# A change to a kernel

A Trainium2 kernel in raw Bass. Each change is traced through the code before it is run; then its result is given, and at the end why.

## The inputs

From the reference program:

~~~python
D_MODEL = 1024
BATCH = 1
SEQ = 1024
DEPTH = 1
DEC_BATCH = 1
DEC_SEQ = 512
PAST_LEN = 128
HEAD_DIM = 64
NA_HEADS = 8
WG_HEADS = 8
WG_KV_HEADS = 2
WG_GROUP = WG_HEADS // WG_KV_HEADS
NA_WIDTH = NA_HEADS * HEAD_DIM
WG_WIDTH = WG_HEADS * HEAD_DIM
WG_KV_WIDTH = WG_KV_HEADS * HEAD_DIM
MIX_WIDTH = NA_WIDTH + WG_WIDTH
IN_WIDTH = 3 * NA_WIDTH + WG_WIDTH + 2 * WG_KV_WIDTH
D_FF = -(-8 * D_MODEL // (3 * 256)) * 256
GRID_W = 64
NA_WIN_ROWS = 8
NA_WIN_COLS = 16
N_META = 16
WINDOW = 128
BLOCK = 128
T5_BUCKETS = 32
T5_MAX_DIST = 128
EPS = 1e-6
NEG_INF = -1e30
SPLITS = (NA_WIDTH, 2 * NA_WIDTH, 3 * NA_WIDTH, 3 * NA_WIDTH + WG_WIDTH,
          3 * NA_WIDTH + WG_WIDTH + WG_KV_WIDTH)
kernel_name = "hybrid_na_swa_encoder"
_drawn_inputs = setup_inputs
def setup_inputs(seed: int = 0) -> dict:
    key = jax.random.key(seed)
    ks = jax.random.split(key, 20)
    f32 = jnp.float32
    def nrm(k, shape, scale):
        return jax.random.normal(k, shape, f32) * scale
    def gain(k, shape):
        return 1.0 + 0.02 * jax.random.normal(k, shape, f32)
    return {
        "x_prompt": nrm(ks[0], (BATCH, SEQ, D_MODEL), 1.0),
        "x_sample": nrm(ks[1], (DEC_BATCH, DEC_SEQ, D_MODEL), 1.0),
        "meta_tokens": nrm(ks[2], (N_META, D_MODEL), 1.0),
        "t5_table": nrm(ks[3], (T5_BUCKETS, WG_HEADS), 0.1),
        "norm1_g": gain(ks[4], (DEPTH, D_MODEL)),
        "w_in": nrm(ks[5], (DEPTH, D_MODEL, IN_WIDTH), D_MODEL ** -0.5),
        "qn_a_g": gain(ks[6], (DEPTH, HEAD_DIM)),
        "kn_a_g": gain(ks[7], (DEPTH, HEAD_DIM)),
        "rpb_a": nrm(ks[8], (DEPTH, NA_HEADS, 2 * NA_WIN_ROWS - 1, 2 * NA_WIN_COLS - 1), 0.1),
        "qn_b_g": gain(ks[9], (DEPTH, HEAD_DIM)),
        "kn_b_g": gain(ks[10], (DEPTH, HEAD_DIM)),
        "sink_b": nrm(ks[11], (DEPTH, WG_HEADS), 0.5),
        "outn_a_g": gain(ks[12], (DEPTH, NA_WIDTH)),
        "outn_b_g": gain(ks[13], (DEPTH, WG_WIDTH)),
        "w_out": nrm(ks[14], (DEPTH, MIX_WIDTH, D_MODEL), MIX_WIDTH ** -0.5),
        "norm2_g": gain(ks[15], (DEPTH, D_MODEL)),
        "w_gate": nrm(ks[16], (DEPTH, D_MODEL, D_FF), D_MODEL ** -0.5),
        "w_up": nrm(ks[17], (DEPTH, D_MODEL, D_FF), D_MODEL ** -0.5),
        "w_down": nrm(ks[18], (DEPTH, D_FF, D_MODEL), D_FF ** -0.5),
    }
def setup_inputs(seed=0):
    import zlib
    import numpy as np
    out = dict(_drawn_inputs(seed))
    spreads = {}
    factors = {'qn_a_g': 4.822,
     'kn_a_g': 5.285,
     'qn_b_g': 4.968,
     'kn_b_g': 4.933,
     'sink_b': 8.0,
     'outn_a_g': 15.765,
     'outn_b_g': 15.586,
     'norm2_g': 5.117,
     't5_table': 3.443,
     'rpb_a': 3.094}
    for name, (base, spread) in spreads.items():
        noise = np.random.default_rng([zlib.crc32(name.encode()), seed]).standard_normal(out[name].shape)
        drawn = base * np.exp(spread * noise) if base else spread * noise
        out[name] = __import__('jax').numpy.asarray(drawn.astype(out[name].dtype))
    for name, factor in factors.items():
        out[name] = (out[name] * factor).astype(out[name].dtype)
    return out
~~~

## The kernel

This version passes the check below. Parts that the changes do not touch are left out, as marked.

~~~python
from contextlib import ExitStack
import numpy as np
import concourse.bass as bass
from concourse import mybir
F32 = mybir.dt.float32
F32R = mybir.dt.float32r
ALU = mybir.AluOpType
ACT = mybir.ActivationFunctionType
P = 128
D = 1024
KT = D // P
SEG = 512
NSEG = 3
NA = 8
HD = 64
META = 16
# ... lines 17 to 46 left out
def hybrid_encoder_layer(nc, x_prompt, x_sample, meta_tokens, t5_table, norm1_g, w_in, qn_a_g, kn_a_g,
# ... lines 48 to 53 left out
    def at(name, shape, dtype, offset):
        size = 4
        for s in shape[1:]:
            size *= s
        assert offset % 32 == 0 and BASE + offset + size <= END, (name, offset, size)
        return nc.alloc_sbuf_tensor_at(name, list(shape), dtype, offset=BASE + offset)
    class Region:
        def __init__(self, offset):
            self.offset = offset
        def __call__(self, name, shape, dtype=F32):
            t = at(name, shape, dtype, self.offset)
# ... lines 65 to 70 left out
    ident = r("ident", [P, P])
# ... lines 72 to 83 left out
    qm = r("qm", [P, NSEG, KT, SEG])
    qm_at = [small + g * KT * SEG * 4 for g in range(NSEG)]
    spare = at("spare", [P, SLOTS, 2 * SEG], F32, r.offset)
# ... lines 87 to 113 left out
    raw = [s(f"raw{i}", [P, SEG + META]) for i in range(2)]
# ... lines 115 to 133 left out
    sq_kv = at("sq_kv", [P, SEG], F32, s.offset)
# ... lines 135 to 145 left out
    rt_kv = at("rt_kv", [P, SEG], F32, s.offset)
# ... lines 147 to 152 left out
    assert v_at + 3 * 10240 <= s.offset and s.offset + 2 * D * 4 <= v_at + 4 * 10240
    wo_early = [at(f"wo_early{k}", [P, D], F32, (early_at if k < 2 else s.offset) + k % 2 * D * 4)
                for k in range(4)]
    xn = [s(f"xn{i}", [P, D]) for i in range(2)]
    g2 = s("g2", [P, D])
    junk2 = s("junk2", [P, D])
    osq = s("osq", [P, KT, P])
    osum = [s(f"osum{i}", [P, 2, P]) for i in range(2)]
    y_at = END - BASE - 12 * D * 4
    y_at -= y_at % 32
    assert s.offset <= y_at
    y = at("y", [P, 12, D], F32, y_at)
    raw_at = y_at - KT * 2 * P * 4
    assert s.offset <= raw_at
    graw = at("graw", [P, KT, 2 * P], F32, raw_at)
# ... lines 168 to 171 left out
    dl1_at = s.offset
# ... lines 173 to 176 left out
    uraw = s("uraw", [P, KT, 2 * P])
    t_at = s.offset
    act_f = s("act_f", [P, 2, SEG])
    acth, actl = s("acth", [P, 2, SEG], F32R), s("actl", [P, 2, SEG], F32R)
    e1, u2, u5 = (s(n, [P, 2 * P]) for n in ("e1", "u2", "u5"))
# ... lines 182 to 188 stand in the diff
    table_a = nc.dram_tensor("table_a", [2, 3, NA, P, WIN], F32, kind="Internal").ap()
    table_b = nc.dram_tensor("table_b", [3, NA, P, KEYS], F32, kind="Internal").ap()
    y_dram = nc.dram_tensor("y_dram", [8, P, D], F32, kind="Internal").ap()
    rt_dram = nc.dram_tensor("rt_dram", [16, 16, P], F32, kind="Internal").ap()
    ht_dram = nc.dram_tensor("ht_dram", [P, KT, SEG], F32, kind="Internal").ap()
    with ExitStack() as ctx:
        bank = [ctx.enter_context(nc.psum_tensor(f"bank{i}", [P, 512], F32)) for i in range(8)]
        def sem(name):
            return ctx.enter_context(nc.semaphore(name))
# ... lines 198 to 289 left out
        mix_add = sem("mix_add")
# ... lines 291 to 293 left out
        turned2_out = sem("turned2_out")
# ... lines 295 to 297 left out
        turned2 = sem("turned2")
# ... lines 299 to 306 left out
        act_lo = sem("act_lo")
        y_add = sem("y_add")
        y_spilled = [sem(f"y_spilled{i}") for i in range(4)]
        y_again = [sem(f"y_again{t}") for t in range(4)]
        stored = [sem(f"stored{t}") for t in range(4)]
        s_done = sem("s_done")
# ... lines 313 to 319 left out
        prod = sem("prod")
# ... lines 321 to 323 left out
        def wait(eng, s, v):
            if not isinstance(v, int) or v > 0:
                eng.wait_ge(s, v)
        def waits_apart(eng, *waits):
            for s, v in waits:
                wait(eng, s, v)
# ... lines 330 to 548 left out
        PASS = NF // 2
# ... lines 550 to 557 left out
        X, Y, Z, W = (bank[i][:, 0:2 * P] for i in (0, 1, 2, 3))
# ... lines 559 to 561 left out
        S_NEEDED = {1: 4, 2: 3, 4: 2, 5: 4}
        ST_POOL = (0, 3, 4, 5, 6)
        T_NEEDED = {1: 4, 2: 4, 4: 6, 6: 8}
        def quarters(raw):
            return {(i, j): raw[:, 4 * j:4 * j + 4, P * i:P * i + P] for i in range(2) for j in range(2)}
# ... lines 567 to 584 left out
        def _(sp):
# ... lines 586 to 614 left out
            def lay_out_a0(c):
                R, W = GEO["prompt"]
# ... lines 617 to 646 left out
            with nc.allow_non_contiguous_dma("bias rows of 31 and per-head gains"):
                sp.dma_start(ident[:, :], c_ident).then_inc(ident_in, 16)
# ... lines 649 to 673 left out
                for q, seq in enumerate(("prompt", "sample")):
                    R, W = GEO[seq]
# ... lines 676 to 700 left out
            def bias_load(h):
                H = Head(h)
                head = H.p * 2 + H.hh
                if H.group == "A":
                    if h % 16 == 0:
                        sp.wait_ge(table_a_out[h // 16], 16 * H.cols)
                    else:
                        wait(sp, bias_ready, max(H.rows_free, h // 16 * 16))
# ... lines 709 to 735 left out
            def lay_out_a1(c):
                R, W = GEO["sample"]
# ... lines 738 to 789 left out
            def ffn_load(raw, cols, s_in, c):
                sp.dma_start(raw[:, :, :], cols[:, :, bass.ds(c * 2 * P, 2 * P)]).then_inc(s_in, 16)
# ... lines 792 to 804 left out
            def ffn_cycle(c, g, q):
                last = q == PASS - 1 and g == NSEG - 1
# ... lines 807 to 819 left out
                if q == 0 and g == 0:
                    sp.wait_ge(turned2, 24)
                    for i in (2, 3):
                        sp.wait_ge(y_spilled[i], 32)
# ... lines 824 to 837 left out
            for t in range(4, 12):
                sp.wait_ge(mix_add, 2 * t + 2)
                sp.dma_start(y_dram[t - 4], y[:, t, :]).then_inc(y_spilled[(t - 4) // 2], 16)
                if t == 7:
                    sp.wait_ge(y_spilled[0], 32)
# ... lines 843 to 846 left out
            for t in range(4):
                sp.wait_ge(stored[t], 16 * NSEG)
        @blk.gpsimd
        def _(pool):
# ... lines 851 to 897 left out
            def meta_values(h):
                H = Head(h)
                wait(pool, o_done, H.bd_free // GROUP)
                for j, src in enumerate((vmh, vml)):
# ... lines 902 to 916 left out
            def keep_meta(g):
                pool.wait_ge(expd, GROUP * g + GROUP)
                wait(pool, m_turned, g - 1)
# ... lines 920 to 922 left out
            def attention(seq):
# ... lines 924 to 933 left out
                for h in range(first, end):
# ... lines 935 to 946 left out
                    if first < h < end - ahead:
                        pool.wait_ge(bias_ready, h + ahead + 1)
                        wait(pool, meta_kept, H.first // GROUP + 1 if H.nt > GROUP else 0)
# ... lines 950 to 978 left out
            def standing_low(n, raw, i):
                pool.wait_ge(st_hi, n * 7 + i + 1)
                pool.tensor_tensor(stl[:, i, :, :], standing(raw, i), f32(sth[:, i, :, :]), ALU.subtract
                                   ).then_inc(st_lo_pool, 1)
# ... lines 983 to 986 left out
            def ffn_cycle(c, g, q):
                if q != 0 or g:
                    down_low(c - 1)
                for i in ST_POOL:
                    standing_low(c * 2 + 1, uraw, i)
                if q != PASS - 1 or g != NSEG - 1:
                    for i in ST_POOL:
                        standing_low(c * 2 + 2, graw, i)
            for i in ST_POOL:
                if i == 5:
                    pool.wait_ge(turned2, 22)
                standing_low(0, graw, i)
            cycles(pool, ffn_cycle)
            down_low(LAST - 1)
        @blk.scalar
        def _(act):
            def norm_root(m, rows, x):
                wait(act, ss_done, m)
# ... lines 1005 to 1008 left out
            def norm():
                tiles = norm_tiles()
                def evac(m, rows, c0):
                    for b in range(2):
                        act.wait_ge(turned, 2 * m + b + 1)
                        src = bank[2 * (m % 2) + b][:, 0:4 * rows].rearrange("p (k c) -> p k c", c=rows)
# ... lines 1015 to 1040 left out
            def take_out(g, H):
# ... lines 1042 to 1049 left out
                elif g:
                    act.wait_ge(*((normed, 13 * g) if slot == 0 else (v_turned, 5 * g)))
                if is_normed(H):
                    sq = squares(g, kind)[0]
                    for u0, w, b, _ in us:
                        act.activation(raw[slot][:, u0:u0 + w], b[:, 0:w], ACT.Copy)
# ... lines 1056 to 1060 left out
                for j, (_, _, b, _) in enumerate(us):
                    src, dst = b[:, 0:n], raw[1][:, j * n:(j + 1) * n]
                    if kind == "kv":
                        W, rows = (16 if g == 2 else 8), n // GRID
                        src = src.rearrange("p (r t c) -> p t r c", r=rows, c=W)
                        dst = raw[1][:, 0:SEG].rearrange("p (t r c) -> p t r c", r=8, c=W)
# ... lines 1067 to 1074 left out
            def root(g, H):
# ... lines 1076 to 1078 left out
                if kind == "q":
                    if H >= 2:
                        act.wait_ge(normed, normed_of(g, H - 2))
                    elif g:
                        wait(act, k_lo, 5 * g)
                else:
                    wait(act, k_lo, value_of(g, H) - 1)
# ... lines 1086 to 1089 left out
            def value_high(g, H):
# ... lines 1091 to 1094 left out
                if g == 0:
                    op = act.activation(vmh[:, (value_of(g, H) - 1) * P:value_of(g, H) * P], bank[5][:, 0:P],
# ... lines 1097 to 1166 left out
            def raise_p(n):
# ... lines 1168 to 1170 left out
                wait(act, pv_done, n // 2 - RING + 1)
                act.activation(turned_to(pth, n), bank[2 + n % 2][:, 0:k * P].rearrange("p (k c) -> p k c", c=P),
                               ACT.Copy).then_inc(p_hi, 1)
            def raise_meta(g):
                act.wait_ge(m_turned, g + 1)
                act.wait_ge(p_turned, min(GROUP * g + 6, 128 if g < 32 else 192))
                wait(act, o_done, g - 1)
                act.activation(pmhl[0:64, g % 2, :], bank[3][0:64, WIN:WIN + P], ACT.Copy).then_inc(m_hi, 1)
# ... lines 1179 to 1194 left out
            def attention(seq):
# ... lines 1196 to 1198 left out
                for n in range(n0, n1 + 8):
# ... lines 1200 to 1207 left out
                    if pair is not None:
# ... lines 1209 to 1211 left out
                        wait(act, rt_stored, 16 * pair)
                        act.activation(rt_sb[0:rows, :], bank[2][0:rows, WIN:WIN + P], ACT.Copy
# ... lines 1214 to 1249 left out
            def group_root(i, slot, first=False):
                act.wait_ge(o_ss, i * 2 + slot + 1)
                if not first:
                    act.wait_ge(mix_add, (i - 1) * 4 + slot * 2 + 2)
                act.activation(group_rms[slot][:, :], bank[6][:, 0:2], ACT.Sqrt, bias=eps[:, :], scale=2.0 / D
# ... lines 1255 to 1258 left out
            def mix_ss(i, slot, first=False):
                tile_ = i * 2 + slot
                act.wait_ge(mix_add, i * 4 + slot * 2 + 2)
                if not first:
                    act.wait_ge(y_root, tile_)
                act.activation(junk2[:, :], y[:, bass.ds(tile_, 1), :].rearrange("p o c -> p (o c)"), ACT.Square,
                               accum_out=ssq[:, bass.ds(tile_, 1)]).then_inc(y_ss, 1)
                act.wait_ge(y_ss, tile_ + 1)
                act.activation(rms[:, bass.ds(tile_, 1)], ssq[:, bass.ds(tile_, 1)], ACT.Sqrt, bias=eps[:, :],
                               scale=1.0 / D).then_inc(y_root, 1)
            def mix_out(i, slot):
                for b in range(2):
                    act.wait_ge(turned2, i * 4 + slot * 2 + b + 1)
                    act.activation(mix_tile(i, slot)[:, 4 * b:4 * b + 4, :],
                                   bank[4 + b][:, :].rearrange("p (k c) -> p k c", c=P), ACT.Copy
                                   ).then_inc(turned2_out, 1)
# ... lines 1275 to 1283 left out
            for slot in range(2):
                mix_split(1, slot)
                mix_group(1, slot)
                mix_ss(0, slot, slot == 0)
            act.wait_ge(o_scaled, 16)
            with act.Fori(2, 5) as i:
                for slot in range(2):
                    mix_split(i, slot)
                    mix_group(i, slot)
                    mix_ss(i - 1, slot)
                    mix_out(i - 2, slot)
            for slot in range(2):
                mix_split(5, slot)
                if slot == 0:
                    mix_group(5, 0)
                else:
                    group_square(5, 1)
                mix_ss(4, slot)
                mix_out(3, slot)
            group_root(5, 1)
            def standing_high(n, raw, i):
                if i in S_NEEDED:
                    act.wait_ge(s_done, n * 4 + S_NEEDED[i])
                wait(act, prod, n * 7 + i - 6)
                act.activation(sth[:, i, :, :], standing(raw, i), ACT.Copy).then_inc(st_hi, 1)
            def moving_high(g, i):
                if i in T_NEEDED:
                    act.wait_ge(t_done, 8 * g + T_NEEDED[i])
                wait(act, prod, 14 * PASS * g + i - 6)
                act.activation(mvh[:, i, :, :], moving(g, i), ACT.Copy).then_inc(mv_hi, 1)
            def block21(n, raw, s_in, c):
                act.wait_ge(s_in, (c + 1) * 16)
                wait(act, st_lo_dve, n * 2)
                act.activation(A21_OR_S2, quarters(raw)[1, 0], ACT.Copy).then_inc(a21_out, 1)
            def down_high(c):
                act.wait_ge(down_in, (c + 1) * 32)
                wait(act, down_mm, c * 8)
                for j in range(2):
                    act.activation(dh[j][:, :], draw[j][:, :], ACT.Copy).then_inc(down_hi, 1)
            def first_product(n):
                act.wait_ge(prod, n * 7 + 1)
                wait(act, comb, n * 5 - 4)
                act.activation(e1[:, :], X, ACT.Copy).then_inc(e_done, 1)
            def silu(at_, src, s, v):
                act.wait_ge(s, v)
                act.activation(hidden(*at_), src, ACT.Silu).then_inc(silu_done, 1)
            def act_high(c):
                wait(act, down_mm, c * 8)
                for j in range(2):
                    act.wait_ge(m_done, c * 4 + 3 + j)
                    act.activation(acth[:, j, :], act_f[:, j, :], ACT.Copy).then_inc(act_hi, 1)
            def ffn_cycle(c, g, q):
                gate_n, up_n = c * 2, c * 2 + 1
                last = q == PASS - 1 and g == NSEG - 1
                def up_high(i):
                    standing_high(up_n, uraw, i)
                def gate_high(i):
                    if not last:
                        standing_high(c * 2 + 2, graw, i)
                    if q == PASS - 1 and not last:
                        moving_high(g + 1, i)
                if q != 0 or g:
                    block21(up_n, uraw, up_in, c)
# ... lines 1347 to 1356 stand in the diff
                    silu(at_, hidden(*at_), comb, gate_n * 5 + 3 + i)
                if last:
                    down_high(c)
                else:
                    block21(c * 2 + 2, graw, gate_in, c + 1)
# ... lines 1362 to 1385 stand in the diff
        @blk.vector
        def _(dve):
            dve.memset(eps[:, :], EPS).then_inc(eps_ready, 1)
            dve.memset(ones[:, :], 1.0)
            dve.memset(kmeta[:, :, META:MK].bitcast(F32), 0.0)
            def line_sums():
# ... lines 1392 to 1394 left out
                for k, c0 in enumerate(range(0, LEN_T5, 512)):
                    n = min(512, LEN_T5 - c0)
                    dve.wait_ge(line_mm, k + 1)
                    op = dve.tensor_tensor(line_b[:, c0:c0 + n], bank[5 + k][0:NA, 0:n], band[:, c0:c0 + n], ALU.add)
# ... lines 1399 to 1405 left out
            def norm():
                tiles = norm_tiles()
                def evac(m, rows, c0):
                    for b in range(2):
                        dve.wait_ge(turned_hi, 2 * m + b + 1)
                        src = bank[2 * (m % 2) + b][:, 0:4 * rows].rearrange("p (k c) -> p k c", c=rows)
# ... lines 1412 to 1421 left out
            def first_queries(seq):
                first = HEADS_OF[seq][0]
                for i, q in enumerate(qs[seq]):
# ... lines 1425 to 1430 left out
            def divide(g, H):
                kind, i, slot = half_step(H)
                raw_, rt = raw[slot], squares(g, kind)[1][slot]
# ... lines 1434 to 1448 left out
            def value_low(g, H):
# ... lines 1450 to 1454 left out
                if g == 0:
                    op = dve.tensor_tensor(vml[:, (v - 1) * P:v * P], bank[5][:, 0:P],
# ... lines 1457 to 1473 left out
            def project(g):
                for H in range(18):
# ... lines 1476 to 1481 left out
                    elif g == 1:
# ... lines 1483 to 1488 left out
                    elif H >= 2 and half_step(H - 2)[0] != "q" and H % 2 == 0:
                        key_low(g, H - 2)
                    elif g == 1 and H == 0:
# ... lines 1492 to 1502 left out
            def last_keys(g, k):
# ... lines 1504 to 1512 left out
                op = dve.scalar_tensor_tensor(out=rt_kv[:, c], in0=raw[0][:, c], scalar=gains[:, 3:4],
# ... lines 1514 to 1522 left out
            def highest(n):
# ... lines 1524 to 1528 left out
                if n % GROUP == 0:
                    wait(dve, p_turned, n - GROUP)
                    wait(dve, meta_kept, n // GROUP - 1)
                dve.wait_ge(scored, n + 1)
                dve.tensor_tensor_reduce(logit[:, n % (2 * GROUP), 0:w], bank[n % 2][:, 0:w], H.bias_of(t),
                                         -1.0, 3e38, ALU.add, ALU.min, negm[:, h % 2, t:t + 1]).then_inc(maxed, 1)
            def lower_p(n):
# ... lines 1536 to 1538 left out
                dve.tensor_tensor(turned_to(ptl, n), bank[2 + n % 2][:, 0:k * P].rearrange("p (k c) -> p k c", c=P),
                                  f32(turned_to(pth, n)), ALU.subtract).then_inc(p_lo, 1)
            def keep_meta(g):
                dve.wait_ge(expd, GROUP * g + GROUP)
                wait(dve, m_turned, g - 1)
# ... lines 1544 to 1546 left out
            def lower_meta(g):
# ... lines 1548 to 1550 left out
                dve.tensor_tensor(pm[64:P, :], bank[3][0:64, WIN:WIN + P], f32(pm[0:64, :]), ALU.subtract
# ... lines 1552 to 1558 left out
            def attention(seq):
# ... lines 1560 to 1570 left out
                for n in range(n0, n1 + 9):
# ... lines 1572 to 1586 left out
                    if n0 <= n - 2 < n1:
                        lower_p(n - 2)
                        h, t = where(n - 2)
                        if t == Head(h).nt - 1:
                            dve.wait_ge(expd, n - 1)
                            wait(dve, rt_turned, h // 2)
# ... lines 1593 to 1609 left out
            project(2)
            attention("sample")
            for k in range(KT):
                dve.wait_ge(wo_hi, k + 1)
                dve.scalar_tensor_tensor(out=wol[:, k, :], in0=wo_raw(k), scalar=out_gain[:, k:k + 1],
                                         in1=f32(woh[:, k, :]), op0=ALU.mult, op1=ALU.subtract).then_inc(wo_lo, 1)
            def normed2(i, slot, first):
                tile_ = i * 2 + slot
                dve.wait_ge(y_root, tile_ + 1)
                r_ = rms[:, bass.ds(tile_, 1)]
                dve.reciprocal(r_, r_).then_inc(y_inv, 1)
                dve.wait_ge(y_inv, tile_ + 1)
                if not first:
                    dve.wait_ge(turned2, tile_ * 2 - 2)
                dve.scalar_tensor_tensor(out=xn[slot][:, :],
                                         in0=y[:, bass.ds(tile_, 1), :].rearrange("p o c -> p (o c)"),
                                         scalar=r_, in1=g2[:, :], op0=ALU.mult, op1=ALU.mult).then_inc(xn2_done, 1)
            def group_sums(i, slot):
                dve.wait_ge(o_sq, i * 2 + slot + 1)
                dve.tensor_reduce(osum[slot][:, :, :], osq[:, :, :].rearrange("p (g k) c -> p g c k", g=2),
                                  mybir.AxisListType.X, ALU.add).then_inc(o_sum, 1)
# ... lines 1631 to 1634 left out
            def mix_adds(i, slot, half):
# ... lines 1636 to 1638 left out
                for group in range(2):
                    if group:
                        dve.wait_ge(mix_part, i * 4 + slot * 2 + half + 1)
                    op = dve.scalar_tensor_tensor(
                        out=yt, in0=bank[2 * half + group][:, :],
                        scalar=group_rms[slot][:, group:group + 1], in1=yt, op0=ALU.mult, op1=ALU.add)
                    op.then_inc(mix_add if group else mix_part, 1)
            def mixed(i, before):
                for slot in range(2):
# ... lines 1648 to 1654 left out
                    if before is not None:
                        normed2(before, slot, isinstance(before, int))
            mixed(0, None)
            mixed(1, 0)
            for part in (1, 2):
# ... lines 1660 to 1675 stand in the diff
                                  ).then_inc(st_lo_dve, 1)
            def token_sum(g, n):
                i, piece = n // 2, slice(n % 2 * 2, n % 2 * 2 + 2)
                t = [t_[:, piece, :] for t_ in tsum[g]]
                if i in (1, 3):
                    dve.wait_ge(t_done, 8 * g + n - 1)
                a = quarter(g, *((0, 1), (1, 1), (1, 1), (1, 0))[i])[:, piece, :]
                b = (quarter(g, 0, 0)[:, piece, :], t[0], quarter(g, 0, 1)[:, piece, :], t[1])[i]
                dve.tensor_tensor(t[i], a, b, ALU.subtract).then_inc(t_done, 1)
            def moving_low(g, i):
                dve.wait_ge(mv_hi, 7 * g + i + 1)
                dve.tensor_tensor(mvl[:, i, :, :], moving(g, i), f32(mvh[:, i, :, :]), ALU.subtract
                                  ).then_inc(mv_lo, 1)
            def first_sums(n):
                dve.wait_ge(prod, n * 7 + 2)
                dve.wait_ge(e_done, n + 1)
                dve.tensor_tensor(u2[:, :], Y, e1[:, :], ALU.add).then_inc(comb, 1)
                dve.wait_ge(prod, n * 7 + 3)
                dve.wait_ge(comb, n * 5 + 1)
                dve.tensor_tensor(u5[:, :], Z, u2[:, :], ALU.add).then_inc(comb, 1)
            def last_sum(n, i, dst):
                dve.wait_ge(prod, n * 7 + 5 + i)
                dve.wait_ge(comb, n * 5 + 2)
                dve.tensor_tensor(dst, (W, Z, W)[i], (u5, u5, u2)[i][:, :], ALU.add).then_inc(comb, 1)
            def times(c, n, i):
                if i < 0:
                    dve.wait_ge(prod, n * 7 + 4)
# ... lines 1703 to 1706 left out
                dve.tensor_tensor(a_, X if i < 0 else (Y, Z, W)[i], a_, ALU.mult).then_inc(m_done, 1)
            def act_low(c, j):
                dve.wait_ge(act_hi, c * 2 + j + 1)
                dve.tensor_tensor(actl[:, j, :], act_f[:, j, :], f32(acth[:, j, :]), ALU.subtract).then_inc(act_lo, 1)
# ... lines 1711 to 1719 left out
            def ffn_cycle(c, g, q):
                first = q == 0 and g == 0
                last = q == PASS - 1 and g == NSEG - 1
                gate_n, up_n = c * 2, c * 2 + 1
                turn = q == PASS - 1 and not last
# ... lines 1725 to 1751 stand in the diff
                if not last:
                    weight_sums(c * 2 + 2, graw)
                first_sums(up_n)
                if not last:
                    standing_low(c * 2 + 2, graw, 1)
# ... lines 1757 to 1803 stand in the diff
                act_low(LAST - 1, j)
            for t in range(4):
                add_down(LAST - 1, NSEG - 1, None, t)
        @blk.tensor
        def _(pe):
            pe.wait_ge(ident_in, 16)
            def line_products():
                pe.wait_ge(const_in, 16 * 13)
                pe.wait_ge(t5_in, 16 * 3)
                for k, c0 in enumerate(range(0, LEN_T5, 512)):
                    n = min(512, LEN_T5 - c0)
                    pe.matmul(bank[5 + k][0:NA, 0:n], t5_sb[:, :], bucket[:, c0:c0 + n], start=True, stop=True
                              ).then_inc(line_mm, 1)
            def norm():
                for m, rows, _, _ in norm_tiles():
                    pe.wait_ge(xn_done, m + 1)
                    for b in range(2):
                        wait(pe, turned_lo, 2 * (m - 2) + b + 1)
                        for k in range(4):
                            c = (4 * b + k) * P
                            op = pe.transpose(bank[2 * (m % 2) + b][:, k * rows:(k + 1) * rows],
                                              xt[m % 3][0:rows, c:c + P], ident[0:rows, 0:rows])
# ... lines 1826 to 1828 left out
            def x_turn(n):
                g = n // 4
                pe.wait_ge(xn_done, 5 + n + 1)
                for b in range(2):
                    wait(pe, staged, 2 * n - 1 + b if n % 4 else 0)
                    for k in range(4):
                        op = pe.transpose(turn_banks(g)[b][:, k * P:(k + 1) * P],
                                          xs[n % 2][:, b, k * P:(k + 1) * P], ident[:, :])
# ... lines 1837 to 1861 left out
            def after(g, H):
                kind, i, slot = half_step(H)
                v = v_number(g, kind, i)
                if is_normed(H):
# ... lines 1866 to 1869 left out
                    wait(pe, root_done, j - 1 if kind == "q" and H else j)
                    if H == 0:
                        wait(pe, v_lo, 5 * g)
                    if g == 0 and kind != "q":
                        wait(pe, v_lo, v)
# ... lines 1875 to 1881 left out
                wait(pe, v_lo, v)
                if g == 0 and H == 9:
                    pe.wait_ge(staged, 8)
                for src, rows, b, c0 in v_turns(g, kind):
                    op = pe.transpose(b[0:rows, c0:c0 + P], src, ident[:, :])
                if g == 0:
                    pe.wait_ge(root_done, normed_number(g, kind, 0, i) + 1)
                    op = pe.transpose(bank[5][:, 0:P], vtm[:, :], ident[:, :])
                op.then_inc(v_turned, 1)
            def project(g):
                for H in range(18):
# ... lines 1893 to 1895 left out
                    elif g == 1:
# ... lines 1897 to 1901 left out
            def scores(n):
# ... lines 1903 to 1912 left out
                wait(pe, maxed, n - 1)
# ... lines 1914 to 1920 left out
            def turn(n, c):
                return pe.transpose(bank[2 + n % 2][:, c * P:(c + 1) * P],
                                    logit[:, n % (2 * GROUP), MK + c * P:MK + (c + 1) * P], ident[:, :])
            def turn_meta(g):
                pe.wait_ge(meta_kept, g + 1)
                pe.transpose(bank[3][0:64, WIN:WIN + P], pmeta[:, g % 2, :], ident[:, :]).then_inc(m_turned, 1)
            def turn_sums(pair):
                nt = Head(2 * pair).nt
                pe.wait_ge(inv_done, 2 * pair + 2)
                pe.transpose(bank[2][0:2 * nt, WIN:WIN + P], rinv[:, 0:2 * nt], ident[:, :]).then_inc(rt_turned, 1)
# ... lines 1931 to 1951 left out
            def attention(seq):
                n0, n1 = TILES[seq]
                pe.wait_ge(q_zero, 1 if seq == "prompt" else 2)
                for n in range(n0 - 1, n1 + 5):
# ... lines 1956 to 1964 left out
                    if summed:
# ... lines 1966 to 1971 left out
                        if fresh:
                            wait(pe, o_out, max(2 * duo // GROUP - 3, n0 // GROUP))
                    pair = pair_beside(m, seq)
                    beside = m % GROUP == 1 and n0 <= m - 5 < n1
                    for i in range(3):
                        if summed and i < 2:
                            op = values(duo, t + side, i, fresh and i == 0)
                        if i == 0 and (chunks or beside or pair is not None):
                            wait(pe, p_lo, min(m - 1, n1))
# ... lines 1981 to 1986 left out
                        if i < chunks:
                            turned = turn(m, i)
# ... lines 1989 to 2005 left out
            def mix(i, first, before, last=False):
                for slot in range(2):
                    if before is not None:
                        turn2(before, slot, isinstance(before, int) and before == 0 and slot == 0)
# ... lines 2010 to 2012 left out
                    for half in range(2):
                        c = slice(half * 512, half * 512 + 512)
                        if not (first and slot == 0):
                            pe.wait_ge(mix_add, i * 4 + slot * 2 + half - 1)
                        for k in range(KT):
                            if first and slot == 0 and half == 0:
                                pe.wait_ge(wo_lo, k + 1)
                            op = product(pe, bank[2 * half + k // 4][:, :],
# ... lines 2021 to 2023 left out
                        if half == 0:
# ... lines 2025 to 2027 left out
                            for group in range(2):
                                op = pe.matmul(bank[6][:, group:group + 1], osum[slot][:, group, :],
                                               ones[:, 0:1], start=(group == 0), stop=True,
                                               skip_group_check=True)
                            op.then_inc(o_ss, 1)
                            if last and slot == 1:
                                turn2(4, 0)
            def turn2(i, slot, first=False):
                pe.wait_ge(xn2_done, i * 2 + slot + 1)
                for b in range(2):
                    if not first:
                        pe.wait_ge(turned2_out, i * 4 + slot * 2 + b - 1)
                    for k in range(4):
                        c = (4 * b + k) * P
                        op = pe.transpose(bank[4 + b][:, k * P:(k + 1) * P], xn[slot][:, c:c + P], ident[:, :])
                    op.then_inc(turned2, 1)
            mix(0, True, None)
            mix(1, False, None)
            mix(2, False, 0)
            with pe.Fori(3, 5) as i:
                mix(i, False, i - 2)
            mix(5, False, 3, True)
# ... lines 2050 to 2058 stand in the diff
                    if i in ST_POOL:
                        pe.wait_ge(st_lo_pool, n * 5 + ST_POOL.index(i) + 1)
                    else:
                        pe.wait_ge(st_lo_dve, n * 2 + i)
                    if i in (0, 1, 2, 4) and gate:
                        wait(pe, m_done, c * 4 - 4 + (1, 2, 3, 0, 4)[i])
                    elif i == 0:
                        pe.wait_ge(silu_done, c * 4 + 1)
                    elif i in (1, 2, 4):
                        pe.wait_ge(comb, n * 5 - 5 + (0, 1, 4, 0, 5)[i])
                    elif i == 3:
# ... lines 2070 to 2075 left out
                    op.then_inc(prod, 1)
            def down(c, tiles, first=False):
                pe.wait_ge(down_lo, c * 2 + 2)
                pe.wait_ge(act_lo, c * 2 + 2)
# ... lines 2080 to 2089 left out
            def ffn_cycle(c, g, q):
                first = q == 0 and g == 0
                seven_products(c * 2, c, g, q, True)
                tiles = down_tiles(g, q)
                start = g == 0 and q == 1
                if not first and len(tiles[0]):
                    down(c - 1, tiles[0], start)
                seven_products(c * 2 + 1, c, g, q, False)
                if first:
                    turn2(5, 1)
                    pe.wait_ge(turned2_out, 24)
                elif len(tiles[1]):
                    down(c - 1, tiles[1], start and not len(tiles[0]))
            cycles(pe, ffn_cycle)
            down(LAST - 1, range(4))
def shape_constants():
    ident = np.eye(P, dtype=np.float32)
# ... lines 2107 to 2111 left out
    for q, seq in enumerate(("prompt", "sample")):
        R, W = GEO[seq]
# ... lines 2114 to 2134 left out
    return {"c_ident": ident, "c_head_mean": head_mean, "c_block": block, "c_mask_a": mask,
# ... lines 2136 to 2139 left out
def kernel(**inputs):
# ... lines 2141 to 2150 left out
    for i, shape in enumerate(_OUTS):
# ... lines 2152 to 2155 left out
~~~

## The check

Each version is built for the chip and then run in the instruction-level simulator with its race detector on. The run must end, and the outputs must be finite and agree with the reference within bounds. A version can fail by a data race, a semaphore race, a deadlock, NaN or inf, wrong values, a read of memory that it has not written, or a refusal by the build. The simulator fills memory that was never written with NaN and refuses most reads of bytes that still belong to an earlier tile. The race detector takes semaphore waits and drains, with what follows from them, as order. Queue order serves between TensorE's matmuls and transposes, except in the row-tile case below; on another engine it does not order a compute instruction's write after an earlier compute instruction's read, whatever the distance. It also counts as data races, when nothing orders them, two engines on one PSUM bank and 32-partition quadrant, reads included; two matmuls from different row tiles of one tiling mode into one bank and quadrant; and two Pool instructions in which different Q7 cores both read or both write the same 16 partitions, the cores being counted from each operand's start partition. A wait on an engine's compute instruction covers its earlier compute instructions. Most reads of SBUF or PSUM bytes last written under another tensor's name are refused, padding included.

## Change 1, to the kernel above

~~~diff
--- before.py
+++ after.py
@@ -182,7 +182,7 @@
     draw = [draw0, s("draw1", [P, D])]
     dh, dl = [dh0, s("dh1", [P, D], F32R)], [dl0, dl1]
     assert BASE + s.offset <= END
-    tsum = [[at(f"tsum0{i}", [P, 4, 2 * P], F32, a) for i, a in enumerate((dl1_at, t_at, t_at + 4096, t_at + 8192))]]
+    tsum = [[at(f"tsum0{i}", [P, 4, 2 * P], F32, a) for i, a in enumerate((t_at, t_at + 4096, dl1_at, t_at + 8192))]]
     tsum += [[at(f"tsum1{i}", [P, 4, 2 * P], F32, qm_at[0] + i * 4096) for i in range(4)]] * 2
     line_a_dram = nc.dram_tensor("line_a_dram", [6, NA, LEN_A], F32, kind="Internal").ap()
     line_b_dram = nc.dram_tensor("line_b_dram", [3, NA, LEN_B], F32, kind="Internal").ap()
@@ -1347,10 +1347,16 @@
                     act_high(c - 1)
                     down_high(c - 1)
                     first_product(gate_n)
-                for i in range(3):
-                    up_high(i)
-                wait(act, act_lo, c * 2)
-                silu((0, 0), X, prod, gate_n * 7 + 4)
+                if q == 0 and g == 0:
+                    up_high(0)
+                    silu((0, 0), X, prod, gate_n * 7 + 4)
+                    up_high(1)
+                    up_high(2)
+                else:
+                    for i in range(3):
+                        up_high(i)
+                    wait(act, act_lo, c * 2)
+                    silu((0, 0), X, prod, gate_n * 7 + 4)
                 for i in range(3, 7):
                     up_high(i)
                 for i, at_ in enumerate(ORDER):
@@ -1362,24 +1368,27 @@
                 first_product(up_n)
                 for i in range(7):
                     gate_high(i)
-                if q == 0 and g == 0:
-                    mix_out(5, 1)
+                    if q == 0 and g == 0 and i >= 5:
+                        mix_out(5, i - 5)
             block21(0, graw, gate_in, 0)
             mix_ss(5, 0)
             mix_out(4, 0)
             act.wait_ge(mix_mm, 24)
             for i in range(7):
+                if i == 0:
+                    standing_high(0, graw, 0)
+                    moving_high(0, 0)
+                    mix_out(4, 1)
+                    continue
                 moving_high(0, i)
                 standing_high(0, graw, i)
-                if i == 0:
-                    mix_out(4, 1)
-                elif i == 2:
+                if i == 2:
                     act.wait_ge(y_spilled[2], 32)
                     first_product(0)
                 elif i == 3:
                     block21(1, uraw, up_in, 0)
-            mix_ss(5, 1)
-            mix_out(5, 0)
+                elif i == 4:
+                    mix_ss(5, 1)
             act.activation(ssq[:, 0:1], eps[:, :], ACT.Silu)
             cycles(act, ffn_cycle)
             act_high(LAST - 1)
@@ -1660,16 +1669,21 @@
                 dve.wait_ge(y_in[part], 16)
             with dve.Fori(2, 5) as i:
                 mixed(i, i - 1)
-            def weight_sums(n, raw):
+            def bank_sums(n, raw):
                 a = quarters(raw)
                 dve.wait_ge(a21_out, n + 1)
                 dve.tensor_tensor(S1, A21_OR_S2, a[1, 1], ALU.add).then_inc(s_done, 1)
                 dve.tensor_tensor(a[1, 0], a[0, 0], A21_OR_S2, ALU.subtract).then_inc(s_done, 1)
                 dve.wait_ge(s_done, n * 4 + 2)
                 dve.tensor_tensor(A21_OR_S2, S1, a[0, 0], ALU.subtract).then_inc(s_done, 1)
+            def fourth_sum(n, raw):
+                a = quarters(raw)
                 wait(dve, st_lo_pool, n * 5)
                 dve.wait_ge(s_done, n * 4 + 3)
                 dve.tensor_tensor(sum4[:, :, :], a[0, 1], A21_OR_S2, ALU.subtract).then_inc(s_done, 1)
+            def weight_sums(n, raw):
+                bank_sums(n, raw)
+                fourth_sum(n, raw)
             def standing_low(n, raw, i):
                 dve.wait_ge(st_hi, n * 7 + i + 1)
                 dve.tensor_tensor(stl[:, i, :, :], standing(raw, i), f32(sth[:, i, :, :]), ALU.subtract
@@ -1725,27 +1739,27 @@
                 def tokens_low(i):
                     if turn:
                         moving_low(g + 1, i)
-                if q == 0 and g == 1:
-                    dve.wait_ge(turned2_out, 24)
+                if q == 1 and g < 2:
+                    dve.wait_ge(turned2_out, 16 + 8 * g)
                 def tokens_sum(n):
-                    if q in (0, 1) and g < NSEG - 1 and n < 4:
-                        token_sum(g + 1, 4 * q + n)
+                    if q == 1 and g < NSEG - 1:
+                        token_sum(g + 1, n)
                 tiles = down_tiles(g, q)
                 if not first:
                     act_low(c - 1, 0)
                     act_low(c - 1, 1)
-                weight_sums(up_n, uraw)
                 if not first:
+                    weight_sums(up_n, uraw)
                     first_sums(gate_n)
                 standing_low(up_n, uraw, 1)
-                standing_low(up_n, uraw, 2)
+                if not first:
+                    standing_low(up_n, uraw, 2)
                 for i in range(3):
                     last_sum(gate_n, i, hidden(*ORDER[i]))
+                    if first and i == 1:
+                        standing_low(up_n, uraw, 2)
                 if first:
-                    normed2(5, 1, False)
-                    dve.wait_ge(turned2_out, 16)
-                    for n in range(4):
-                        tokens_sum(n)
+                    fourth_sum(up_n, uraw)
                 else:
                     for t in tiles[0]:
                         add_down(c - 1, g, q, t, tokens_sum)
@@ -1757,47 +1771,51 @@
                 tokens_low(0)
                 if not last:
                     standing_low(c * 2 + 2, graw, 2)
+                if first:
+                    for slot in range(2):
+                        normed2(5, slot, False)
                 times(c, up_n, -1)
                 for i in range(3):
                     last_sum(up_n, i, (Y, Z, W)[i])
                     times(c, up_n, i)
-                    if i < 2:
-                        tokens_low(1 + i)
-                tokens_low(3)
+                    if i == 0:
+                        tokens_low(1)
                 if not first:
                     for t in tiles[1]:
                         add_down(c - 1, g, q, t, tokens_sum)
-                        if t < 3:
-                            tokens_low(4 + t)
+                        tokens_low(2 + t)
+                    if turn:
+                        tokens_low(6)
             group_sums(5, 0)
             group_inverses(5, 0)
+            dve.wait_ge(turned2_out, 8)
+            dve.wait_ge(y_spilled[1], 32)
+            for n in range(4):
+                token_sum(0, n)
             for half in range(2):
                 mix_adds(5, 0, half)
             normed2(4, 0, False)
             group_sums(5, 1)
             normed2(4, 1, False)
-            dve.wait_ge(turned2_out, 8)
-            dve.wait_ge(y_spilled[1], 32)
-            for n in range(4):
-                token_sum(0, n)
+            token_sum(0, 4)
+            token_sum(0, 5)
             group_inverses(5, 1)
             mix_adds(5, 1, 0)
             weight_sums(0, graw)
-            normed2(5, 0, False)
-            token_sum(0, 4)
-            token_sum(0, 5)
+            moving_low(0, 0)
             mix_adds(5, 1, 1)
-            moving_low(0, 0)
             standing_low(0, graw, 1)
             moving_low(0, 1)
             standing_low(0, graw, 2)
             moving_low(0, 2)
+            moving_low(0, 3)
             dve.wait_ge(y_spilled[2], 32)
             token_sum(0, 6)
             token_sum(0, 7)
-            moving_low(0, 3)
             first_sums(0)
-            for i in range(4, 7):
+            moving_low(0, 4)
+            bank_sums(1, uraw)
+            for i in range(5, 7):
                 moving_low(0, i)
             cycles(dve, ffn_cycle)
             for j in range(2):
@@ -2050,9 +2068,9 @@
             turn2(4, 1)
             def seven_products(n, c, g, q, gate):
                 for i in range(7):
-                    if i == 0 and gate and q == 0 and g == 0:
-                        pe.wait_ge(mix_add, 24)
-                    if i == 2 and gate and q == 0 and g == 0:
+                    if i in (0, 2) and gate and q == 0 and g == 0:
+                        pe.wait_ge(mix_add, 23 + i // 2)
+                    if i == 6 and not gate and q == 0 and g == 0:
                         turn2(5, 0)
                     if gate and q == 0:
                         pe.wait_ge(mv_lo, 7 * g + i + 1)
~~~

### Trace

1. Hunks in diff order.
 - `tsum0` addresses are permuted: tsum00 at `t_at`, tsum01 at `t_at+4096`, tsum02 at `dl1_at`, tsum03 unchanged.
 - ACT first cycle: `silu((0, 0))` now sits between `up_high(0)` and `up_high(1)`, and `act_lo` is not waited on there.
 - ACT `gate_high` loop: `mix_out(5, 0)` follows i=5 and `mix_out(5, 1)` follows i=6 (banks 4 and 5, `turned2_out`).
 - ACT prologue: `standing_high(0, graw, 0)` precedes `moving_high(0, 0)`, `mix_ss(5, 1)` moves to i=4, and `mix_out(5, 0)` leaves.
 - DVE: `weight_sums` is split into `bank_sums` (3 increments of `s_done`) and `fourth_sum` (1).
 - DVE first cycle: `weight_sums(up_n)` is gone and `fourth_sum(up_n)` comes after the last sums. `standing_low(…, 2)` moves after the second `last_sum`. Token sums run only in q=1. `normed2(5, …)` comes after `standing_low(2, graw, 2)`.
 - DVE prologue: token sums 0–3 run earlier, and `bank_sums(1, uraw)` is added after `moving_low(0, 4)`.
 - PE: `mix_add` 23 is waited on before product 0 and 24 before product 2. `turn2(5, 0)` moves before up product 6.

2. The `tsum` swap. tsum00 now takes the 4096 bytes of `act_f`, which is [P,2,512] of 4 bytes = 4096. tsum01 takes `acth`, tsum03 stays on `actl`, and `e1` starts at `t_at+12288`, outside all of them. Could the earlier silu, if `hidden` lies in `act_f`, overwrite tsum00 while it is being read? `T_NEEDED` gives items 1 and 2 the count 4 (t0 and t1), item 4 the count 6, and item 6 the count 8. Silu waits for prod 4. PE waits for `mv_lo` i+1 before each gate product with q=0, so prod 4 implies `mv_lo` 4, past items 1 and 2. Token sum 2 also reads t0, and `moving_high` for item 1 waits for `t_done` 4. The definitions of `moving` and `hidden` are left out, but the printed counts agree with this placement.

3. dl1 is now first written by token sums 4 and 5. Before, it was written by sums 0 and 1, after the same `dve.wait_ge(y_spilled[1], 32)`. Both waits still stand ahead of every token sum.

4. Prologue progress. Can ACT reach `block21(1, …)`? It needs `st_lo_dve` 2, that is DVE `standing_low(0, graw, 1)` and `(…, 2)`.
 - Those need `st_hi` 2 and 3.
 - ACT's `standing_high(0, graw, 1)` needs `s_done` 4, and the DVE `weight_sums(0, graw)` before it gives 1, 2, 3, 4.
 - `moving_low(0, 0)` now precedes `mix_adds(5, 1, 1)` and waits for `mv_hi` 1. ACT reaches that after `mix_mm` 24. PE's last half waits for `mix_add` 5*4+2+1-1 = 22, supplied by `mix_adds(5, 0, 1)` earlier on DVE. No cycle arises.

5. `bank_sums(1, uraw)` waits for `a21_out` 2, supplied by `block21(1, …)` at ACT i=3. DVE has already passed `moving_low(0, 4)`, whose `mv_hi` 5 comes at ACT i=4. The three operations bring `s_done` to 5, 6, 7. Nothing after it in the DVE prologue (`moving_low` 5 and 6) calls `fourth_sum`, so `s_done` stands at 7 on entry to the cycles.

6. `mix_ss(5, 1)` at i=4 needs `mix_add` 24. `mix_adds(5, 1, 1)` gives it before DVE asks for anything from ACT beyond i=0, and the y_root chain is ACT's own, so this move closes.

7. First cycle, c=0, n=1 for the up weights. ACT queue order:
 - `up_high(0)`: item 0 is not in `S_NEEDED`, so it goes and `st_hi` becomes 8.
 - `silu((0, 0), X, prod, 4)`: it waits for a gate product that the prologue has prepared.
 - `up_high(1)` is `standing_high(1, uraw, 1)`. Its first line is `act.wait_ge(s_done, n * 4 + S_NEEDED[i])`, with `S_NEEDED = {1: 4, 2: 3, 4: 2, 5: 4}`. The value is 1*4+4 = 8.

 DVE queue order with `first` true:
 - `weight_sums(up_n, uraw)` and `first_sums` are skipped.
 - `standing_low(up_n, uraw, 1)` waits for `st_hi` n*7+i+1 = 9.
 - Only much later, after three `last_sum` calls and `standing_low(…, 2)`, comes `fourth_sum(up_n, uraw)`, the producer of `s_done` 8.

8. Can `st_hi` reach 9 otherwise? The printed increment is in `standing_high`, the seven per n matching the `n * 7 + i + 1` waits. By step 7 it is 7 + 1 = 8, and the ninth is ACT item 1, blocked on `s_done` 8.

 Can `s_done` reach 8 otherwise? The waits `n * 4 + 2` and `n * 4 + 3` fix four increments per n, all in the two DVE helpers. `weight_sums(0)` gives 4 and `bank_sums(1)` gives 3, so the value is 7. The eighth is `fourth_sum(1)`, behind the blocked DVE wait. Its own `st_lo_pool` 5 is irrelevant, since DVE never gets there. Each engine has its own instruction stream, as the Trainium skill's architecture overview states, and a wait at its head holds what follows. ACT therefore waits on DVE and DVE on ACT.

9. Would an omitted wrapper avoid this branch? `cycles` is not printed, but the q=0, g=0 cycle must occur, as `first` and the c=0 counts show. In the old order `weight_sums(up_n, uraw)` stood before `standing_low(up_n, uraw, 1)` and supplied 8, so the loss is specific to this hunk.

10. Remaining places.
 - PE `mix_add` 23 before product 0 matches `mix_adds(5, 1, 0)`, whose banks 0 and 1 are done. Count 24 before product 2 covers banks 2 and 3.
 - `turn2(5, 0)` before up product 6 needs `xn2_done` 11. DVE would give it after `standing_low(2, graw, 2)`, which needs `st_hi` 17. ACT's item 2 there needs prod 10, below the 13 already issued. ACT's `mix_out(5, 0)` after i=5 needs `turned2` 22 and prod 13, before product 14. This ordering is consistent by itself but is never reached.
 - Token sums at q=1 wait for `turned2_out` 16 or 24, both reachable in form.

11. Weighing. No earlier unordered access was found in the prologue. The cross wait in step 7 holds on every schedule: ACT at `s_done` ≥ 8 with 7 reached, DVE at `st_hi` ≥ 9 with 8 reached. PE and Pool would then run dry on the missing standing operands. The forecast is a deadlock in the first feed-forward cycle.

Verdict before the run: it deadlocks (chance of passing: 3 in 100).

### Result

The version deadlocked.

~~~text
DeadlockException: Deadlock detected!
simulate(): machine quiescent with 6 timeline(s) still parked — deadlock:
  Core 0: ACT waits for DVE, DVE waits for ACT.
  The program has branches, so an instruction said to be still to come may never run.
  Core 0: ACT is stuck at I-4611 (EventSemaphore, just before kernel.py:1308): s_done (Sem242) is 7 and must be >= 8. DVE I-7782 (TensorTensor, kernel.py:1683) would add 1, but comes 9 instructions after I-7768, where DVE is stuck; 88 more instructions would add to it.
  Core 0: DVE is stuck at I-7768 (TensorTensor, kernel.py:1689): st_hi (Sem244) is 8 and must be >= 9. ACT I-4612 (Activation, kernel.py:1308) would add 1, but comes 1 instruction after I-4611, where ACT is stuck; 159 more instructions would add to it.
  Core 0: PE is stuck at I-15375 (EventSemaphore, just before kernel.py:335): st_lo_pool (Sem246) is 3 and must be >= 4. PL I-1811 (TensorTensor, kernel.py:981) would add 1, but comes 1 instruction after I-1810, where PL is stuck; 116 more instructions would add to it.
  Core 0: SP is stuck at I-711 (DMACopy, kernel.py:791): st_lo_pool (Sem246) is 3 and must be >= 5. PL I-1811 (TensorTensor, kernel.py:981) would add 1, but comes 1 instruction after I-1810, where PL is stuck; 116 more instructions would add to it.
  Core 0: PL is stuck at I-1810 (EventSemaphore, just before kernel.py:981): turned2 (Sem219) is 20 and must be >= 22. PE I-15492 (Matmult, kernel.py:2060) would add 1, but comes 108 instructions after I-15375, where PE is stuck; 3 more instructions would add to it.
~~~

## Trying a fix

Step 7 found the first loop: ACT needs `s_done` 8 with 7 reached, DVE needs `st_hi` 9 with 8 reached. The message holds a second loop that the trace missed. PE's gate product 5 needs `st_lo_pool` 4 with 3 reached; Pool waits before `standing_low(0, graw, 5)` for `turned2` 22 with 20 reached. The change moved `turn2(5, 0)`, which supplies 21 and 22, behind that product, and moved its input `normed2(5, 0)` into the first cycle. `fourth_sum(1)` itself needs `st_lo_pool` 5, so both loops must open. The Pool wait likely guards `xn[0]`, reused by the low standing slots, so it stays. A repair puts `fourth_sum` before `standing_low(up_n, uraw, 1)`, the turn before gate product 2 and its normalisation in the prologue.

~~~diff
--- before.py
+++ after.py
@@ -1752,4 +1752,6 @@
                     weight_sums(up_n, uraw)
                     first_sums(gate_n)
+                else:
+                    fourth_sum(up_n, uraw)
                 standing_low(up_n, uraw, 1)
                 if not first:
@@ -1759,7 +1761,5 @@
                     if first and i == 1:
                         standing_low(up_n, uraw, 2)
-                if first:
-                    fourth_sum(up_n, uraw)
-                else:
+                if not first:
                     for t in tiles[0]:
                         add_down(c - 1, g, q, t, tokens_sum)
@@ -1773,6 +1773,5 @@
                     standing_low(c * 2 + 2, graw, 2)
                 if first:
-                    for slot in range(2):
-                        normed2(5, slot, False)
+                    normed2(5, 1, False)
                 times(c, up_n, -1)
                 for i in range(3):
@@ -1803,4 +1802,5 @@
             mix_adds(5, 1, 0)
             weight_sums(0, graw)
+            normed2(5, 0, False)
             moving_low(0, 0)
             mix_adds(5, 1, 1)
@@ -2071,5 +2071,5 @@
                     if i in (0, 2) and gate and q == 0 and g == 0:
                         pe.wait_ge(mix_add, 23 + i // 2)
-                    if i == 6 and not gate and q == 0 and g == 0:
+                    if i == 2 and gate and q == 0 and g == 0:
                         turn2(5, 0)
                     if gate and q == 0:
~~~

`normed2(5, 0)` gives `xn2_done` 11, PE then gives `turned2` 22, Pool reaches `st_lo_pool` 5, and `fourth_sum(1)` gives `s_done` 8 before DVE asks for `st_hi` 9. `mix_out(5, 0)` can stay late, since in the first cycle only `turn2(5, 1)` reuses its banks. Risks remain in parts never yet reached: the early silu over tsum00, the eight token sums packed into q=1 through a left-out `add_down`, and the new `tokens_low` spacing. A pass is more likely than not. Chance of passing: 77 in 100.

The patched version passed the check.

The patched version passed; it was not run on a chip. The patch cures both loops, adding no wait. It gives up the late `normed2(5, 0)` and `turn2(5, 0)`, and DVE needs Pool's fifth result before the last sums. No hunk was tested alone. The forecast lists "the early silu" among parts "never yet reached", but ACT had passed it. `xn[0]` and "only `turn2(5, 1)` reuses its banks" guess at left-out lines.

## Why change 1 failed

The deciding rule comes from the code: a wait holds back every later increment on its own queue, so no increment may stand behind a wait that depends on it. It decides both loops. Before the change, `weight_sums(up_n, uraw)` stood ahead of DVE's first low part of the up weights, and PE made the turn at gate product 2. The Trainium skill's page on hangs lists unsatisfiable semaphore waits as a cause, so a chip would hang too (not run).

The trace in hindsight. The forecast of a deadlock was right. Steps 7 and 8 decided it, and the message confirms their counts.

Step 10 is false: "This ordering is consistent by itself but is never reached". The printed `pool.wait_ge(turned2, 22)` precedes Pool's item 5, gate product 5 needs `st_lo_pool` 0*5+3+1 = 4, and `turn2(5, 0)` now comes after that product. PE and Pool therefore deadlock by themselves.

Step 11 is false: "PE and Pool would then run dry on the missing standing operands". `st_hi` is 8, so all seven gate highs exist; Pool stops on `turned2` 20 against 22, and PE stops on the low part that Pool therefore does not make.

Step 2 leaned on left-out `moving` and `hidden`. The failing run settles the `s_done` count of step 5 and that ACT passed the moved `silu`; the patched version passed with the `tsum` swap in place.

To carry over. When a sum or a transpose is moved later in an engine's queue, list every wait on its semaphore in all other engines, prologue loops included, and check that none that needs the moved increment feeds an instruction ahead of the new place. After finding one cycle, count the remaining engines' waits separately.
